# A change to a kernel

A Trainium2 kernel in Tile. Each change is traced through the code before it is run; then its result is given, and at the end why.

## The inputs

From the reference program:

~~~python
D_MODEL = 2048
BATCH = 1
SEQ = 128
DEPTH = 1
DEC_BATCH = 1
DEC_SEQ = 256
PAST_LEN = 128
GRID_W = 64
HEAD_DIM = 128
W_A = D_MODEL // 4
W_B = D_MODEL // 4
W_C = D_MODEL // 4
W_D = D_MODEL // 4
N_HEADS_A = W_A // HEAD_DIM
N_HEADS_B = W_B // HEAD_DIM
N_GROUPS_D = 4
GROUP_D = W_D // N_GROUPS_D
POOL_WINDOWS = (2, 4, 8, 16)
CHUNK_A = 64
CHUNK_B = 128
CONV_W = 3
D_FF = 5632
EPS = 1e-6
SPLIT_SIZES = (W_A,) * 5 + (W_B,) * 2 + (W_C,) * 3 + (W_D,)
D_IN = sum(SPLIT_SIZES)
SPLIT_POINTS = [int(v) for v in np.cumsum(SPLIT_SIZES)[:-1]]
kernel_name = 'hymba_style_diffusion_hgrn2_sgu_conv_pool_step'
_first_inputs = setup_inputs
_narrow_inputs = setup_inputs
~~~

The reference program's inputs, by name, type and shape:

~~~text
x_prompt: float32 [1, 128, 2048]
x_sample: float32 [1, 256, 2048]
c: float32 [1, 2048]
state_hgrn: float32 [1, 1, 2, 4, 128, 128]
c_ctx: float32 [2048]
w_ada: float32 [1, 2048, 12288]
b_ada: float32 [1, 12288]
norm_mix: float32 [1, 2048]
norm_ffn: float32 [1, 2048]
w_in: float32 [1, 2048, 5632]
lb_logits: float32 [1, 2, 512]
hgrn_norm: float32 [1, 512]
sgu_norm: float32 [1, 512]
w_sgu: float32 [1, 4, 128, 128]
b_sgu: float32 [1, 4, 128]
w_conv_c: float32 [1, 3, 512]
w_pool: float32 [1, 4, 128, 128]
pool_scale: float32 [1, 512]
w_out: float32 [1, 2048, 2048]
w_up: float32 [1, 2048, 11264]
w_conv_ffn: float32 [1, 3, 11264]
w_down: float32 [1, 5632, 2048]
norm_final: float32 [2048]
~~~

## The kernel

This version passes the check below.

~~~python
import numpy as np
import concourse.bass as bass
import concourse.tile as tile
from concourse import mybir
from concourse._compat import with_exitstack
F32 = mybir.dt.float32
F32R = mybir.dt.float32r
U8 = mybir.dt.uint8
AF = mybir.ActivationFunctionType
ALU = mybir.AluOpType
PSUM = bass.MemoryType.PSUM
P = 128
D = 2048
KD = D // P
T = 384
TP = 128
TS = 256
NG = 3
D_FF = 5632
GRID_W = 64
EPS = 1e-6
RANGES = ((0, TP, 0), (TP, T, 1))
WINDOWS = (2, 4, 8, 16)
LEVELS = (1, 2, 4, 8, 16, 32, 64)
PAD = 8
PW = PAD + TP + 2 * PAD + TS + PAD
OFF = (PAD, PAD + TP + 2 * PAD)
W_V, W_GBV, W_U, W_DX, W_CC, W_CH, W_CB, W_H0 = range(8)
N_WIN = 11
DUOS = ((W_V, W_GBV), (W_U, W_DX))
ROUNDS = ((0, 2), (2, 6), (6, 16))
ADA_PE = ((3, (0, 1)), (4, (0,)))
ADA_LAST = (4, (1,))
ADA_HELD = 8
ADA_DVE = ((2, (0, 1, 2, 3)), (5, (0, 1, 2, 3)))
START = ((), ((1,), (2,)), ((3, 4), (5, 6), (7,)))
WARM = (6, 8)
START_DVE = (3,)
RATE2 = 1.1
PARTS = ((0, 16), (16, 14), (30, 14))
SMALLS = (
    ("c", 32), ("norm_mix", 16), ("norm_ffn", 16), ("norm_final", 16), ("b_ada", 96),
    ("hgrn_norm", 4), ("sgu_norm", 4), ("pool_scale", 4), ("lb", 8),
    ("wcc", 12), ("wcf", 264),
)
T_DMA = 1.46
TABLES = (AF.Silu, AF.Sigmoid, AF.Gelu_apprx_tanh, AF.Exp, AF.Sqrt)
T_MM = 0.165
T_MM512 = 0.218
class Engine:
    def __init__(self, eng, pipe, key, fixed, slow, fast, quick):
        self._e, self._p, self._k = eng, pipe, key
        self._f, self._s, self._q, self._quick = fixed, slow, fast, quick
    table = None
    def __getattr__(self, name):
        f = getattr(self._e, name)
        if name == "dma_start":
            return f
        rate = self._q if name in self._quick else self._s
        def call(*args, **kw):
            out = kw["out"] if "out" in kw else args[0]
            n = 1
            for d in out.shape[1:]:
                n *= d
            cost = self._f + rate * n
            if name == "activation":
                cost += 0.09 * any(not isinstance(kw.get(x, 0.0), float) for x in ("scale", "bias"))
                func = kw.get("func", args[2])
                if func in TABLES and func != self.table:
                    self.table, cost = func, cost + 1.28
            self._p.book(self._k, cost)
            return f(*args, **kw)
        return call
class Pipe:
    def __init__(self, nc, pools, look_dma, look_split, backlog):
        self.nc = nc
        self.V = Engine(nc.vector, self, "d", 0.075, 1.04e-3, 0.52e-3, ("tensor_copy", "tensor_scalar"))
        self.S = Engine(nc.scalar, self, "a", 0.1, 0.83e-3, 0.83e-3, ())
        self.pools = pools
        self.LD, self.LS = look_dma, look_split
        self.backlog = backlog
        self.chunks = []
        self.threads = []
        self.now = 0.0
        self.clock = {"d": 0.0, "a": 0.0, "q": 12.0}
        self.end = 0.0
    def add(self, **chunk):
        self.chunks.append(dict(chunk, n=len(self.chunks)))
    def book(self, key, cost):
        self.clock[key] = max(self.clock[key], self.now) + cost
        self.end = max(self.end, self.clock[key])
    def dma(self, c):
        raw = self.pools[self.home(c)].tile([P, 1024], F32, tag="raw", name="raw")
        self.nc.sync.dma_start(raw, c["src"])
        c["raw"] = raw
        self.clock["q"] = max(self.clock["q"], self.now) + T_DMA
        c["there"] = self.clock["q"] + 2.0
    until = 0
    def home(self, c):
        if c.get("spare") is not None:
            return "spare"
        if "home" not in c:
            c["home"] = "pairs" if self.turn % 9 % 2 and c["n"] < self.until else "raw"
            self.turn += 1
        return c["home"]
    turn = 0
    def split(self, c):
        if not c.get("split", True):
            return 0
        def gen():
            c["hi"] = self.pools["hi"].tile([P, 1024], F32R, tag="hi", name="whi")
            c["lo"] = self.pools["lo"].tile([P, 1024], F32R, tag="lo", name="wlo")
            self.S.copy(c["hi"], c["raw"])
            yield
            self.V.tensor_sub(c["lo"], c["raw"], c["hi"].bitcast(F32))
        c["gen"] = gen()
        self.threads.insert(sum(t[0] in self.splits for t in self.threads), [c["gen"], c["there"]])
        self.splits.append(c["gen"])
        return 1
    splits = []
    hold = True
    def spawn(self, gen, delay=0.0):
        self.threads.append([gen, self.clock[delay] + 0.1 if isinstance(delay, str) else self.now + delay])
    def start(self, gen):
        self.spawn(gen)
        self.step(self.threads[-1])
    def step(self, th):
        self.end = self.now
        try:
            wait = next(th[0])
        except StopIteration:
            self.threads.remove(th)
            if th[0] in self.splits:
                self.splits.remove(th[0])
            return False
        th[1] = self.clock[wait] + 0.1 if isinstance(wait, str) else max(self.end, self.now) + (wait or 0.1)
        return True
    def run_threads(self):
        for th in list(self.threads):
            own = th[0] in self.splits
            if own and self.hold:
                continue
            while th in self.threads and th[1] <= self.now and (own or max(self.clock["d"], self.clock["a"]) - self.now < self.backlog):
                self.step(th)
    def finish(self, gen=None):
        while True:
            left = [th for th in self.threads if gen is None or th[0] is gen]
            if not left:
                return
            for th in left:
                while self.step(th):
                    pass
    def run(self):
        n = len(self.chunks)
        nxt, ahead, loaded = 0, 0, 0
        for c in sorted((c for c in self.chunks if "early" in c), key=lambda c: c["early"]):
            self.dma(c)
        for i in range(-1, n):
            while loaded < n:
                if "early" in self.chunks[loaded]:
                    loaded += 1
                    continue
                first = self.chunks[loaded].get("spare")
                if first is not None and i < first:
                    break
                if first is None:
                    home = self.home(self.chunks[loaded])
                    if sum(c.get("home") == home for c in self.chunks[i + 1:loaded]) >= self.LD[home]:
                        break
                self.dma(self.chunks[loaded])
                loaded += 1
            while nxt < loaded and ahead < self.LS + (i >= 0):
                ahead += self.split(self.chunks[nxt])
                nxt += 1
            if i < 0:
                continue
            c = self.chunks[i]
            ahead -= c.get("split", True)
            if c.get("pre"):
                c["pre"]()
            if self.now < c["there"]:
                self.now = c["there"]
                self.run_threads()
            if c.get("gen"):
                self.finish(c["gen"])
            for cost in c["mm"](c):
                self.now += cost
                self.run_threads()
            self.chunks[i] = c = {"spare": c.get("spare"), "home": c.get("home")}
@with_exitstack
def trunk(ctx, tc, a, o):
    nc = tc.nc
    const = ctx.enter_context(tc.tile_pool(name="const", bufs=1))
    wp = ctx.enter_context(tc.tile_pool(name="wp", bufs=1))
    sp = ctx.enter_context(tc.tile_pool(name="sp", bufs=20))
    hp = ctx.enter_context(tc.tile_pool(name="hp", bufs=1))
    tmp = ctx.enter_context(tc.tile_pool(name="tmp", bufs=2))
    psa = ctx.enter_context(tc.tile_pool(name="psa", bufs=5, space=PSUM))
    psm = ctx.enter_context(tc.tile_pool(name="psm", bufs=3, space=PSUM))
    class WPool:
        def __init__(self, bufs):
            self.bufs = bufs
        def tile(self, *args, **kw):
            return wp.tile(*args, bufs=self.bufs, **kw)
    class Spare:
        def tile(self, shape, dtype, tag, name):
            return sp.tile(shape, dtype, tag="s", name=name)
    class Pairs:
        def tile(self, shape, dtype, tag, name):
            return big(name)
    pipe = Pipe(nc, {"spare": Spare(), "pairs": Pairs(), "raw": WPool(5), "hi": WPool(3), "lo": WPool(3)}, {"raw": 5, "pairs": 4}, 2, 2.5)
    V, S, G, PE, SY = pipe.V, pipe.S, nc.gpsimd, nc.tensor, nc.sync
    def slot(name, dtype=F32, shape=(P, 4, T)):
        return sp.tile(list(shape), dtype, tag="s", name=name)
    def row_tile(name):
        return tmp.tile([P, T], F32, name=name, tag="t", bufs=3)
    def wide(name):
        return hp.tile([P, 512], F32, name=name, tag="v2", bufs=4)
    def pair(name):
        return big(name)[:, 0:2 * T].rearrange("p (i t) -> p i t", i=2)
    def big(name):
        return hp.tile([P, 1024], F32, name=name, tag="kq", bufs=4)
    def acc(name):
        return psa.tile([P, 512], F32, tag="acc", name=name)
    def misc(name):
        return psm.tile([P, 512], F32, tag="m", name=name)
    def pe(cost, out, *args, **kw):
        PE.matmul(out, *args, **kw)
        pipe.now += cost
    n_small = sum(n for _, n in SMALLS)
    x = [slot(f"x{i}") for i in range(4)]
    sm = const.tile([P, n_small], F32, name="sm")
    posr = const.tile([P, 32], F32, name="posr")
    pos = wide("pos")
    misc_c = const.tile([P, 2 * P], F32, name="misc_c")
    def load_x(i, t, q):
        q.dma_start(t, a["xT"][i * 512:(i + 1) * 512].rearrange("(k p) t -> p k t", p=P))
    load_x(0, x[0], SY)
    SY.dma_start(posr, a["pos_r"].rearrange("p k c -> p (k c)"))
    SY.dma_start(sm, a["smalls"])
    S.dma_start(misc_c, a["misc"])
    load_x(1, x[1], SY)
    S.dma_start(pos, a["pos_c"].rearrange("p k c -> p (k c)"))
    load_x(2, x[2], SY)
    load_x(3, x[3], SY)
    ident = misc_c[:, 0:P]
    ones = misc_c[:, P:2 * P]
    one1 = misc_c[:, P:P + 1]
    at, off = {}, 0
    for name, n in SMALLS:
        at[name] = sm[:, off:off + n]
        off += n
    cvec = at["c"].rearrange("p (k v) -> p k v", v=2)
    b_ada = at["b_ada"].rearrange("p (i k) -> p i k", k=KD)
    wcc = at["wcc"].rearrange("p (m w) -> p m w", w=3)
    wcf = at["wcf"].rearrange("p (m w) -> p m w", w=3)
    eps = const.tile([P, 1], F32, name="eps")
    G.memset(eps, EPS)
    warm = const.tile([P, 1], F32, name="warm")
    mhalf = const.tile([P, 4], F32, name="mhalf")
    G.memset(mhalf, -0.5)
    masks = const.tile([P, 8, P], U8, name="masks")
    mix = {}
    sqacc = const.tile([P, T], F32, name="sqacc")
    mods = const.tile([P, 6, KD, 2], F32, name="mods")
    def late_constants():
        lower_bounds()
        for i in range(2):
            m = wide("mload")
            G.dma_start(m, a["masks"][:, 512 * i:512 * (i + 1)])
            V.tensor_copy(masks[:, 4 * i:4 * i + 4].rearrange("p l t -> p (l t)"), m)
    def mixer_weights():
        t = slot("mixw", shape=(P, 12, P))
        mix["wsT"], mix["wpl"], mix["bsg"] = t[:, 0:4], t[:, 4:8], t[:, 8:12]
        G.dma_start(mix["wsT"], a["w_sguT"].rearrange("h s p -> s h p"))
        G.dma_start(mix["wpl"], a["w_pool"].rearrange("g i o -> i g o"))
        G.dma_start(mix["bsg"], a["b_sgu"].rearrange("(o n) -> o n", o=1).to_broadcast([P, 512]).rearrange("q (h p) -> q h p", h=4))
    def mixer_state():
        mix["st0"] = slot("st0", shape=(P, 8, P))
        G.dma_start(mix["st0"], a["state"].rearrange("d h k v -> k (d h) v"))
    lb8 = at["lb"]
    lbt = const.tile([P, 4, 8], F32, name="lbt")
    lb, omlb = lbt[:, 0], lbt[:, 1]
    def lower_bounds():
        V.tensor_max(lbt[:, 0], lb8, lb8)
        V.tensor_sub(lbt[:, 1], lb8, lbt[:, 0])
        S.activation(lbt[:, 2], lbt[:, 1], AF.Exp)
        V.reciprocal(lbt[:, 3], lbt[:, 2])
        V.tensor_mul(lbt[:, 2], lbt[:, 2], lbt[:, 3])
        V.tensor_sub(lb, lbt[:, 2], lbt[:, 2])
        V.tensor_scalar(out=omlb, in0=lb, scalar1=-1.0, scalar2=1.0, op0=ALU.mult, op1=ALU.add)
    pick = const.tile([P, 64], F32, name="pick")
    G.memset(pick, 0.0)
    G.memset(pick[:, 31:32], 1.0)
    svp = const.tile([P, 64], F32, name="svp")
    V.memset(svp, 0.0)
    sv = svp[:, 0:2 * KD].rearrange("p (k v) -> p k v", v=2)
    S.activation(sv, cvec, AF.Silu)
    S.activation(warm, eps, AF.Sqrt)
    def mean_square_rows(ps, sq):
        for g in range(NG):
            pe(0.21, ps[:, g:g + 1], sq[:, g * P:(g + 1) * P], one1, start=True, stop=True)
    def rstd_of(ps, n, count, name):
        r = tmp.tile([P, n], F32, name=f"{name}_r")
        V.tensor_scalar(out=r, in0=ps[:, 0:n], scalar1=1.0 / count, scalar2=EPS, op0=ALU.mult, op1=ALU.add)
        q = tmp.tile([P, n], F32, name=f"{name}_q")
        G.tensor_tensor(out=q, in0=r, in1=mhalf[:, 0:n], op=ALU.pow)
        return q
    def diags(q):
        out = []
        for g in range(NG):
            dg = tmp.tile([P, P], F32, name="dg", bufs=3)
            V.tensor_scalar(out=dg, in0=ident, scalar1=q[:, g:g + 1], scalar2=None, op0=ALU.mult)
            out.append(dg)
        return out
    def broadcast_rows(dst, dgs):
        for g in range(NG):
            pe(0.22, dst[:, g * P:(g + 1) * P], ones, dgs[g], start=True, stop=True)
    bc1 = tmp.tile([P, T], F32, name="bc1", bufs=1)
    def add_pos(xt, i, pos, posr):
        lat = xt[:, :, TP:T].rearrange("p k (r c) -> p k r c", c=GRID_W)
        if i < 2:
            add = posr[:, 16 * i:16 * i + 16].rearrange("p (k c) -> p k c", c=4).unsqueeze(3).to_broadcast([P, 4, 4, GRID_W])
        else:
            add = pos[:, 256 * (i - 2):256 * (i - 1)].rearrange("p (k c) -> p k c", c=GRID_W).unsqueeze(2).to_broadcast([P, 4, 4, GRID_W])
        for k in range(4):
            V.tensor_add(lat[:, k], lat[:, k], add[:, k])
    n1 = {}
    def input_squares(i):
        add_pos(x[i], i, pos, posr)
        n1[i] = slot("sq0")
        for k in range(0, 4, 2):
            S.activation(n1[i][:, k:k + 2], x[i][:, k:k + 2], AF.Square)
    def keep_warm(n):
        ps = misc("ps_warm")
        for _ in range(n):
            PE.matmul(ps[:, 0:2 * P], ident, misc_c, start=True, stop=True)
    def input_pairs(i):
        V.tensor_add(n1[i][:, 0:2], n1[i][:, 0:2], n1[i][:, 2:4])
    def input_sums(i):
        if i == 0:
            n1["ps"] = misc("ps_n1")
        for k in range(2):
            PE.matmul(n1["ps"][:, 0:T], ones, n1[i][:, k], start=i == 0 and k == 0, stop=i == 3 and k == 1)
    def input_norm():
        v1 = row_tile("v1")
        S.activation(v1, n1["ps"][:, 0:T], AF.Sqrt, bias=eps, scale=1.0 / D)
        V.reciprocal(bc1, v1)
    def columns(ps, n, place):
        tr = tmp.tile([P, 8, 32], F32, name="tr")
        V.transpose(tr[:, 0:n].rearrange("p j c -> p (j c)"), ps[:, 0:32 * n])
        j0 = 0
        for i, k0, m in place:
            dst = mods[:, i, k0:k0 + m]
            V.tensor_add(dst, tr[:, j0:j0 + m, 0:2], b_ada[:, i, k0:k0 + m].unsqueeze(2).to_broadcast([P, m, 2]))
            if i in (1, 4):
                nm = at["norm_mix" if i == 1 else "norm_ffn"][:, k0:k0 + m]
                V.scalar_tensor_tensor(out=dst, in0=dst, scalar=1.0, in1=nm.unsqueeze(2).to_broadcast([P, m, 2]), op0=ALU.add, op1=ALU.mult)
            j0 += m
    ada_ps = {}
    def ada_pe(src, key, k0, nk, place, then=None):
        w = 256 // nk
        def mm(c):
            if k0 == 0:
                ada_ps[key] = misc("ps_ada")
            ps = ada_ps[key]
            raw = c["raw"].rearrange("p (k s n) -> p k s n", k=nk, s=4)
            for k in range(k0, k0 + nk):
                for s in range(4):
                    PE.matmul(ps[32 * s:32 * s + 32, 0:w], svp[:, 2 * k:2 * k + 32], raw[:, k - k0, s], start=k == 0, stop=k == KD - 1, tile_position=(0, 32 * s))
                yield 0.07 + w * 0.00167
            if k0 + nk == KD:
                def later():
                    columns(ada_ps.pop(key), w // 32, place)
                    yield
                    if then:
                        then()
                pipe.spawn(later(), 0.2)
        return dict(src=src, mm=mm, split=False)
    def ada_mod_pe(i, halves=(0, 1)):
        return [ada_pe(a["w_ada_pe"][i - 2, h, k], (i, h), k, 1, [(i, 8 * h, 8)]) for h in halves for k in range(KD)]
    ada_acc, pending, ada_done = {}, [], {}
    def ada_dve(src, key, k2, place, then=None):
        def mm(c):
            raw = c["raw"].rearrange("p (k n) -> p k n", k=2)
            if k2 == 0:
                while len(pending) > 1:
                    pipe.finish(pending.pop(0))
                ada_acc[key] = [wide("aacc0"), wide("aacc1")]
            t = ada_acc[key]
            for kk in range(2):
                k = 2 * k2 + kk
                for v in range(2):
                    if k == 0:
                        V.tensor_scalar(out=t[v], in0=raw[:, kk], scalar1=sv[:, k, v:v + 1], scalar2=None, op0=ALU.mult)
                    else:
                        V.scalar_tensor_tensor(out=t[v], in0=raw[:, kk], scalar=sv[:, k, v:v + 1], in1=t[v], op0=ALU.mult, op1=ALU.add)
            if k2 == 7:
                def later():
                    ps = misc("ps_mod")
                    for v in range(2):
                        for s in range(4):
                            PE.matmul(ps[32 * s:32 * s + 32, 0:P], pick[:, 31 - v:63 - v], t[v][:, s * P:(s + 1) * P], start=v == 0, stop=v == 1, tile_position=(0, 32 * s))
                    pipe.now += 0.56
                    yield 0.4
                    columns(ps, 4, place)
                    yield
                    if then:
                        then()
                pending.append(later())
                ada_done[key] = pending[-1]
                pipe.spawn(pending[-1], "d")
            yield 0.0
        return dict(src=src, mm=mm, split=False)
    def ada_mod_dve(i, q4s):
        return [ada_dve(a["w_ada_dve"][i - 2, q4, k2], (i, q4), k2, [(i, 4 * q4, 4)]) for q4 in q4s for k2 in range(8)]
    def mm_a(out, wh, wl, xh, xl, first, last):
        PE.matmul(out, wh, xh, start=first, stop=False)
        PE.matmul(out, wh, xl, start=False, stop=False)
        PE.matmul(out, wl, xh, start=False, stop=last)
    def mm_b(out, xh, xl, wh, wl, first, last):
        PE.matmul(out, xh, wh, start=first, stop=False)
        PE.matmul(out, xh, wl, start=False, stop=False)
        PE.matmul(out, xl, wh, start=False, stop=last)
    def split_affine(src, hi, lo, A, B, bc):
        t = row_tile("ht")
        V.tensor_mul(t, src, bc)
        yield
        for t0, t1, v in RANGES:
            S.activation(t[:, t0:t1], t[:, t0:t1], AF.Identity, scale=A[:, v:v + 1], bias=B[:, v:v + 1])
        S.copy(hi, t)
        yield
        V.tensor_sub(lo, t, hi.bitcast(F32))
    hh, hl = [None] * 4, [None] * 4
    def h_slots(i, name):
        hh[i] = slot(f"{name}h{i}", F32R)
        hl[i] = slot(f"{name}l{i}", F32R)
    h_done, h_queue, h_workers = set(), [], []
    def h_worker():
        while h_queue:
            yield from h_make(h_queue.pop(0))
        h_workers.pop()
    def h_make(j):
        if j % 4 == 0:
            h_slots(j // 4, "h")
        parts = split_affine(x[j // 4][:, j % 4], hh[j // 4][:, j % 4], hl[j // 4][:, j % 4], mods[:, 1, j], mods[:, 0, j], bc1)
        if j == 0:
            yield next(parts)
            pipe.hold = False
            pipe.finish(pipe.splits[0])
        yield from parts
        h_done.add(j)
    z = {}
    yh, yl = [None] * 4, [None] * 4
    def y_slots(i):
        yh[i] = slot(f"yh{i}", F32R)
        yl[i] = slot(f"yl{i}", F32R)
    def need_h(n):
        while not all(k in h_done for k in range(n)):
            for th in list(pipe.threads):
                if th in pipe.threads and th[0] not in pipe.splits:
                    pipe.step(th)
    def win_shape(grp):
        return (NG, 512) if grp in (W_V, W_GBV) else (4, T)
    def win_product(grp, out, m, k, hi, lo, first, last):
        w = slice(m * P, (m + 1) * P)
        xh, xl = hh[k // 4][:, k % 4], hl[k // 4][:, k % 4]
        if grp in (W_V, W_GBV):
            mm_b(out, xh[:, w], xl[:, w], hi, lo, first, last)
            return 3 * T_MM512
        mm_a(out[:, 0:T], hi[:, w], lo[:, w], xh, xl, first, last)
        return 3 * T_MM
    def win_duo(i, k):
        def mm(c):
            need_h(k + 1)
            for n, grp in enumerate(DUOS[i]):
                n_acc, width = win_shape(grp)
                if k == 0:
                    z[grp] = slot(f"z{grp}", shape=(P, n_acc, width))
                for m in range(n_acc):
                    t = acc("acc0")
                    s = slice(512 * n, 512 * n + 512)
                    yield win_product(grp, t, m, k, c["hi"][:, s], c["lo"][:, s], True, True)
                    (ev_add if k else ev_first)(z[grp], m, t[:, 0:width])
        return dict(src=a["w_in_1"][i, k], mm=mm)
    def win_group(grp, rnd, evac):
        k_lo, k_hi = ROUNDS[rnd]
        n_acc, width = win_shape(grp)
        accs = []
        out = []
        for k0 in range(k_lo, k_hi, 2):
            def pre(k0=k0):
                if rnd < 2 or grp == 0:
                    need_h(k0 + 2)
                if rnd == 2 and k0 == k_lo:
                    if grp == 0:
                        mixer_weights()
                    if grp == W_CC:
                        late_constants()
                    if grp == W_H0:
                        mixer_state()
            def mm(c, k0=k0):
                if k0 == k_lo:
                    accs.extend(acc(f"acc{m}") for m in range(n_acc))
                    if rnd == 0:
                        z[grp] = slot(f"z{grp}", shape=(P, n_acc, width))
                hi = c["hi"].rearrange("p (k n) -> p k n", k=2)
                lo = c["lo"].rearrange("p (k n) -> p k n", k=2)
                for m in range(n_acc):
                    for kk in range(2):
                        yield win_product(grp, accs[m], m, k0 + kk, hi[:, kk], lo[:, kk], k0 + kk == k_lo, k0 + kk == k_hi - 1)
                    if k0 + 2 == k_hi:
                        evac(z[grp], m, accs[m][:, 0:width])
            out.append(dict(src=a["w_in"][grp, k0 // 2], mm=mm, pre=pre))
        return out
    def ev_first(zt, m, t):
        S.copy(zt[:, m], t)
    def ev_add(zt, m, t):
        V.tensor_add(zt[:, m], t, zt[:, m])
    def ev_gbv(zt, m, t):
        ev_add(zt, m, t)
        if m == NG - 1:
            pipe.spawn(sgu_norm(zt), "d")
    def sgu_norm(zt):
        ms = tmp.tile([P, 4], F32, name="ms")
        for g in range(NG):
            S.activation(zt[:, g], zt[:, g], AF.Gelu_apprx_tanh)
            yield False
        for g in range(NG):
            S.activation(wide("junk"), zt[:, g], AF.Square, accum_out=ms[:, g:g + 1])
            yield False
        yield "a"
        q = rstd_of(ms, NG, 512, "sg")
        yield 0.9
        for g in range(NG):
            S.activation(zt[:, g], zt[:, g], AF.Copy, scale=q[:, g:g + 1])
            yield False
    def ev_u(zt, m, t):
        ev_add(zt, m, t)
        if m == 3:
            pipe.spawn(sgu(zt), "d")
    def sgu(u):
        for h in range(4):
            S.activation(u[:, h], u[:, h], AF.Gelu_apprx_tanh)
            yield False
        gb = z.pop(W_GBV)
        for h in range(4):
            ps = misc("ps_sgu")
            for g in range(NG):
                pe(0.22, ps[:, g * P:(g + 1) * P], gb[:, g, h * P:(h + 1) * P], mix["wsT"][:, h], start=True, stop=True)
            yield
            t = row_tile("sgt").rearrange("p (g t) -> p g t", g=NG)
            V.scalar_tensor_tensor(out=t, in0=ps[:, 0:T].rearrange("p (g t) -> p g t", g=NG), scalar=at["sgu_norm"][:, h:h + 1],
                                   in1=mix["bsg"][:, h].unsqueeze(1).to_broadcast([P, NG, P]), op0=ALU.mult, op1=ALU.add)
            V.tensor_mul(u[:, h], t.rearrange("p g t -> p (g t)"), u[:, h])
            yield
    def ev_dx(zt, m, t):
        ev_add(zt, m, t)
        if m == 3:
            pipe.spawn(pool(z.pop(W_DX)), "d")
    def pool(d):
        inv = slot("inv")
        G.dma_start(inv.rearrange("p m t -> p (m t)"), a["invcnt"].rearrange("(o n) -> o n", o=1).to_broadcast([P, 4 * T]))
        yield 3.0
        y_slots(3)
        for m in range(4):
            w = WINDOWS[m]
            pad = wide("padx")
            G.memset(pad[:, 0:PW], 0.0)
            for (t0, t1, v) in RANGES:
                S.copy(pad[:, OFF[v]:OFF[v] + t1 - t0], d[:, m, t0:t1])
            yield
            cur, nxt, step = pad, wide("pads"), 1
            while step < w:
                n = PW - 2 * step + 1
                V.tensor_add(nxt[:, 0:n], cur[:, 0:n], cur[:, step:step + n])
                cur, nxt, step = nxt, cur, 2 * step
                yield
            for (t0, t1, v) in RANGES:
                s0 = OFF[v] - w // 2
                V.tensor_mul(nxt[:, t0:t1], cur[:, s0:s0 + t1 - t0], inv[:, m, t0:t1])
            V.tensor_sub(d[:, m], nxt[:, 0:T], d[:, m])
            yield
            ps = misc("ps_pool")
            pe(0.65, ps[:, 0:T], mix["wpl"][:, m], d[:, m], start=True, stop=True)
            sc = at["pool_scale"][:, m:m + 1]
            S.activation(yh[3][:, m], ps[:, 0:T], AF.Identity, scale=sc)
            yield
            V.scalar_tensor_tensor(out=yl[3][:, m], in0=ps[:, 0:T], scalar=sc, in1=yh[3][:, m].bitcast(F32), op0=ALU.mult, op1=ALU.subtract)
            yield
    def conv3(dst, src, w, m):
        for (t0, t1, v) in RANGES:
            V.scalar_tensor_tensor(out=dst[:, t0 + 1:t1], in0=src[:, t0:t1 - 1], scalar=w[:, m, 0:1], in1=dst[:, t0 + 1:t1], op0=ALU.mult, op1=ALU.add)
            V.scalar_tensor_tensor(out=dst[:, t0:t1 - 1], in0=src[:, t0 + 1:t1], scalar=w[:, m, 2:3], in1=dst[:, t0:t1 - 1], op0=ALU.mult, op1=ALU.add)
    def ev_ch(zt, m, t):
        ev_add(zt, m, t)
        V.tensor_mul(z[W_CC][:, m], z[W_CC][:, m], zt[:, m])
        S.activation(zt[:, m], z[W_CC][:, m], AF.Copy, scale=wcc[:, m, 1:2])
        if m == 3:
            pipe.spawn(conv(z[W_CC], zt), "a")
    def conv(cc, yc):
        for m in range(4):
            conv3(yc[:, m], cc[:, m], wcc, m)
            yield
        z.pop(W_CC)
    def ev_cb(zt, m, t):
        ev_add(zt, m, t)
        if m == 3:
            def mul():
                yc = z[W_CH]
                for m in range(4):
                    V.tensor_mul(yc[:, m], yc[:, m], zt[:, m])
                    yield
                z.pop(W_CB)
            pipe.spawn(mul(), "d")
    def ev_head(zt, m, t, hd):
        ev_add(zt, m, t)
        if m == 3:
            pipe.spawn(hgrn(zt, hd), "d")
    so = o["state"]
    def hgrn(zt, hd):
        z.pop(W_H0 + hd)
        vt, st0 = z[W_V], mix["st0"]
        Q, F, B = zt[:, 0], zt[:, 1], zt[:, 2]
        for d, y in enumerate((F, B)):
            S.activation(y, y, AF.Sigmoid)
        yield False
        for d, y in enumerate((F, B)):
            c = 4 * d + hd
            S.activation(y, y, AF.Identity, scale=omlb[:, c:c + 1], bias=lb[:, c:c + 1])
        S.activation(zt[:, 3], zt[:, 3], AF.Silu)
        yield
        wk = slot("hw")
        Vf, Vb, Uf, Ub = wk[:, 0], wk[:, 1], wk[:, 2], wk[:, 3]
        kq = pair("kq")
        KM, QM = kq[:, 0], kq[:, 1]
        S.activation(Vf, F, AF.Copy, scale=-1.0, bias=1.0)
        S.activation(Vb, B, AF.Copy, scale=-1.0, bias=1.0)
        V.tensor_mul(Uf, Q, F)
        V.tensor_mul(Ub, Q, B)
        yield
        V.tensor_add(KM, Vf, Vb)
        yield
        sc = Q.rearrange("p (g t) -> p g t", g=NG)
        def products(km, qm):
            ps = misc("ps_sc")
            for g in range(NG):
                s = slice(g * P, (g + 1) * P)
                pe(0.22, ps[:, s], km[:, s], qm[:, s], start=True, stop=True)
            return ps
        def merge(ps, lev):
            V.copy_predicated(sc, masks[:, lev].unsqueeze(1).to_broadcast([P, NG, P]), ps[:, 0:T].rearrange("p (g t) -> p g t", g=NG))
        def halves(ap, b):
            v = ap.rearrange("p (n two b) -> p n two b", two=2, b=b)
            return v[:, :, 0], v[:, :, 1]
        ps = products(KM, Q)
        yield
        merge(ps, 7)
        yield
        for lev, b in enumerate(LEVELS):
            n = T // (2 * b)
            (vf0, _), (_, vb1) = halves(Vf, b), halves(Vb, b)
            (_, uf1), (ub0, _) = halves(Uf, b), halves(Ub, b)
            (k0, k1), (q0, q1) = halves(KM, b), halves(QM, b)
            S.copy(k0, vf0)
            S.copy(k1, vb1)
            S.copy(q0, ub0)
            S.copy(q1, uf1)
            yield
            ps = products(KM, QM)
            (tf0, tf1), (tb0, tb1) = [[t[:, :, 0:1] for t in halves(y, b)] for y in (F, B)]
            V.tensor_mul(uf1, uf1, tf0.to_broadcast([P, n, b]))
            V.tensor_mul(vf0, vf0, tf1.to_broadcast([P, n, b]))
            V.tensor_mul(ub0, ub0, tb1.to_broadcast([P, n, b]))
            V.tensor_mul(vb1, vb1, tb0.to_broadcast([P, n, b]))
            V.tensor_mul(tf0, tf0, tf1)
            V.tensor_mul(tb0, tb0, tb1)
            yield
            merge(ps, lev)
            yield
        pt = misc("ps_vt")
        for i, (vv, g) in enumerate(((Vf, 0), (Vb, 0), (Vf, 1), (Vb, 2))):
            PE.transpose(pt[:, i * P:(i + 1) * P], vv[:, g * P:(g + 1) * P], ident)
        pipe.now += 0.8
        vT = wide("vT")
        S.copy(vT, pt)
        yield
        pS = misc("ps_st")
        for i, g in enumerate((0, 0, 1, 2)):
            pe(0.22, pS[:, i * P:(i + 1) * P], vT[:, i * P:(i + 1) * P], vt[:, g, hd * P:(hd + 1) * P], start=True, stop=True)
        sn = wide("sn")
        S.copy(sn[:, 0:2 * P], pS[:, 0:2 * P])
        G.dma_start(so[0:2, hd].rearrange("d k v -> k d v"), sn[:, 0:2 * P].rearrange("p (d v) -> p d v", d=2))
        yield
        for d, (tt, g) in enumerate(((F, 1), (B, 2))):
            V.scalar_tensor_tensor(out=sn[:, (2 + d) * P:(3 + d) * P], in0=st0[:, 4 * d + hd], scalar=tt[:, g * P:g * P + 1],
                                   in1=pS[:, (2 + d) * P:(3 + d) * P], op0=ALU.mult, op1=ALU.add)
        yield
        po = misc("ps_o")
        for g in range(NG):
            s = slice(g * P, (g + 1) * P)
            parts = [(vt[:, g, hd * P:(hd + 1) * P], sc[:, g])]
            if g == 1:
                parts += [(st0[:, hd], Uf[:, s]), (sn[:, 3 * P:4 * P], Ub[:, s])]
            if g == 2:
                parts += [(sn[:, 2 * P:3 * P], Uf[:, s]), (st0[:, 4 + hd], Ub[:, s])]
            for i, (l, r) in enumerate(parts):
                pe(0.22, po[:, s], l, r, start=i == 0, stop=i == len(parts) - 1)
        osb, o2 = KM, QM
        S.activation(o2, po[:, 0:T], AF.Square)
        S.copy(osb, po[:, 0:T])
        yield
        pm = misc("ps_ms")
        mean_square_rows(pm, o2)
        yield
        qn = rstd_of(pm, NG, P, "hg")
        yield 0.8
        dgs = diags(qn)
        yield
        pb = misc("ps_bc")
        broadcast_rows(pb, dgs)
        if yh[0] is None:
            y_slots(0)
        V.tensor_mul(osb, osb, zt[:, 3])
        yield
        V.scalar_tensor_tensor(out=osb, in0=osb, scalar=at["hgrn_norm"][:, hd:hd + 1], in1=pb[:, 0:T], op0=ALU.mult, op1=ALU.mult)
        yield
        S.copy(yh[0][:, hd], osb)
        yield
        V.tensor_sub(yl[0][:, hd], osb, yh[0][:, hd].bitcast(F32))
    def merge_streams(main, side, rate):
        due, side = 0.0, list(side)
        for c in main:
            pipe.add(**c)
            due += rate
            while side and due >= count(side[:1]):
                due -= count(side[:1])
                add_all(side.pop(0))
        return side
    def count(side):
        return sum(len(c) if isinstance(c, tuple) else 1 for c in side)
    def add_all(c):
        for b in c if isinstance(c, tuple) else (c,):
            pipe.add(**b)
    def pairs(cs):
        return [tuple(cs[i:i + 2]) for i in range(0, len(cs), 2)]
    def rounds(rnd, evac):
        if rnd:
            return [c for g in range(N_WIN) for c in win_group(g, rnd, evac)]
        out = [c for g in range(N_WIN) if g not in sum(DUOS, ()) for c in win_group(g, rnd, evac)]
        out.insert(1, win_duo(0, 1))
        out.insert(3, win_duo(1, 1))
        return out
    def make_h(js):
        h_queue.extend(js)
        for _ in range(min(2 - len(h_workers), len(js))):
            h_workers.append(1)
            pipe.spawn(h_worker())
    def ada_first(j):
        place = [(0, j, 1), (1, j, 1)]
        return [dict(ada_pe(a["w_ada_0"][j, k4], (0, -j), 4 * k4, 4, place, lambda: make_h((j,))), spare=-1) for k4 in range(4)]
    def ada_start(j2):
        def then():
            make_h((2 * j2, 2 * j2 + 1))
        place = [(0, 2 * j2, 2), (1, 2 * j2, 2)]
        if j2 in START_DVE:
            return [ada_dve(a["w_ada_1"][j2 - 1, k2], (0, j2), k2, place, then) for k2 in range(8)]
        return [ada_pe(a["w_ada_1"][j2 - 1, k2], (0, j2), 2 * k2, 2, place, then) for k2 in range(8)]
    def two_by_two(j2):
        cs = ada_start(j2)
        if j2 in START_DVE:
            return [cs[i:i + 2] for i in range(0, 8, 2)]
        return [[c] for c in pairs(cs)]
    for rnd, (k0, k1) in enumerate(ROUNDS):
        ada = [c for j2s in START[rnd] for cs in zip(*[two_by_two(j2) for j2 in j2s]) for b in cs for c in b]
        if rnd == 0:
            t0, t1, d0, d1 = ada_first(0), ada_first(1), win_duo(0, 0), win_duo(1, 0)
            for i, c in enumerate(t0 + [d0, t1[0], d1] + t1[1:]):
                c["early"] = i
            side = t0 + [d0] + t1 + [d1]
        else:
            main = rounds(rnd - 1, ev_first if rnd == 1 else ev_add)
            side = merge_streams(main, ada, count(ada) / (len(main) - 1.0))
        for c in side:
            add_all(c)
    evs = {W_V: ev_add, W_GBV: ev_gbv, W_U: ev_u, W_DX: ev_dx, W_CC: ev_add, W_CH: ev_ch, W_CB: ev_cb}
    last = []
    for g in range(N_WIN):
        if g == W_CB:
            before = len(last)
        last += win_group(g, 2, evs.get(g) or (lambda zt, m, t, hd=g - W_H0: ev_head(zt, m, t, hd)))
    side_dve = [c for i, q4s in ADA_DVE if i == 2 for c in ada_mod_dve(i, q4s)]
    side_pe = [c for i, hs in ADA_PE for c in ada_mod_pe(i, hs)]
    side_pe, held = side_pe[:-ADA_HELD], side_pe[-ADA_HELD:]
    mixed, side_pe = [], pairs(side_pe)
    while side_dve or side_pe:
        mixed += side_dve[:2] + side_pe[:1]
        side_dve, side_pe = side_dve[2:], side_pe[1:]
    mark = last[before]
    side2 = merge_streams(last, mixed, RATE2)
    pipe.until = next(i for i, c in enumerate(pipe.chunks) if c["mm"] is mark["mm"])
    x2, sq_left, FF = [None] * 4, [], {}
    def load_pos():
        P2["pos"] = wide("pos2")
        G.dma_start(P2["pos"], a["pos_c"].rearrange("p k c -> p (k c)"))
    P2 = {}
    def x_pos(i):
        add_pos(x2[i], i, P2["pos"], posr)
        yield
    def residual(t, m, gi):
        pipe.finish(ada_done[gi, m // 4])
        if gi == 2:
            pipe.finish(P2[m // 4])
        for t0, t1, v in RANGES:
            V.scalar_tensor_tensor(out=x2[m // 4][:, m % 4, t0:t1], in0=t[:, t0:t1], scalar=mods[:, gi, m, v:v + 1],
                                   in1=x2[m // 4][:, m % 4, t0:t1], op0=ALU.mult, op1=ALU.add)
    def squares(m):
        def gen():
            xt = x2[m // 4][:, m % 4]
            if m == 0:
                S.activation(sqacc, xt, AF.Square)
                return
            sq = row_tile("sq")
            S.activation(sq, xt, AF.Square)
            yield
            V.tensor_add(sqacc, sqacc, sq)
            sq_left.pop()
        if m:
            sq_left.append(m)
        pipe.spawn(gen(), "d")
    def split_y(i, src):
        y_slots(i)
        for m in range(4):
            S.copy(yh[i][:, m], src[:, m])
            yield
            V.tensor_sub(yl[i][:, m], src[:, m], yh[i][:, m].bitcast(F32))
    def wout_group(q4, ks, first, last):
        accs = []
        out = []
        for n, k0 in enumerate(ks):
            def pre(n=n):
                if first and q4 == 0:
                    if n == 0:
                        for i, src in ((2, W_CH), (1, W_U)):
                            P2["y", i] = split_y(i, z.pop(src))
                            pipe.spawn(P2["y", i])
                        load_pos()
                    if n in (2, 4):
                        pipe.finish(P2["y", 3 - n // 2])
                if first and n == 2:
                    x2[q4] = slot(f"xr{q4}")
                    load_x(q4, x2[q4], G)
                    P2[q4] = x_pos(q4)
                    pipe.spawn(P2[q4], 6.0)
                if last and q4 == 0 and n == 0:
                    pipe.finish()
                    z.pop(W_V)
            def mm(c, n=n, k0=k0):
                if n == 0:
                    accs.extend(acc(f"acc{m}") for m in range(4))
                hi = c["hi"].rearrange("p (k n) -> p k n", k=2)
                lo = c["lo"].rearrange("p (k n) -> p k n", k=2)
                for m in range(4):
                    w = slice(m * P, (m + 1) * P)
                    for kk in range(2):
                        k = k0 + kk
                        mm_a(accs[m][:, 0:T], hi[:, kk, w], lo[:, kk, w], yh[k // 4][:, k % 4], yl[k // 4][:, k % 4],
                             n == 0 and kk == 0, n == len(ks) - 1 and kk == 1)
                        yield 3 * T_MM
                    if n == len(ks) - 1:
                        residual(accs[m], 4 * q4 + m, 2)
                        if last:
                            squares(4 * q4 + m)
            out.append(dict(src=a["w_out"][q4, k0 // 2], mm=mm, pre=pre))
        return out
    main = [c for q4 in range(4) for c in wout_group(q4, (12, 14, 8, 10, 4, 6), True, False)]
    side2 = merge_streams(main, side2, count(side2) / 22.0)
    for c in side2:
        add_all(c)
    room = len(pipe.chunks)
    for q4 in range(4):
        for c in wout_group(q4, (0, 2), False, True):
            pipe.add(**c)
    last_mm = pipe.chunks[-1]["mm"]
    def then_norm(c):
        yield from last_mm(c)
        FF["norm"] = norm_h2()
        pipe.spawn(FF["norm"])
    pipe.chunks[-1]["mm"] = then_norm
    for c in held + ada_mod_pe(*ADA_LAST):
        pipe.add(**dict(c, spare=room))
    gh, gl = {}, {}
    def norm_rows():
        while sq_left:
            yield 0.3
        ps = misc("ps_n2")
        mean_square_rows(ps, sqacc)
        yield 0.3
        q = rstd_of(ps, NG, D, "n2")
        yield 0.9
        dgs = diags(q)
        yield
        bc = misc("ps_bc2")
        broadcast_rows(bc, dgs)
        yield 0.2
        S.copy(bc1, bc[:, 0:T])
        FF["bc"] = bc, bc1
    def norm_h2():
        h_done.clear()
        yield from norm_rows()
        bc_ps, bc = FF["bc"]
        def rest(k0):
            for k in range(k0, KD, 2):
                if hh2[k // 4] is None:
                    h_slots(k // 4, "h2")
                    hh2[k // 4] = True
                yield from split_affine(x2[k // 4][:, k % 4], hh[k // 4][:, k % 4], hl[k // 4][:, k % 4], mods[:, 4, k], mods[:, 3, k], bc_ps[:, 0:T] if k < 2 else bc)
                h_done.add(k)
        hh2 = [None] * 4
        for k0 in range(2):
            pipe.spawn(rest(k0))
    def g_slots(n):
        for i in range((n + 3) // 4):
            gh[i] = slot(f"gh{i}", F32R)
            gl[i] = slot(f"gl{i}", F32R)
    def up_group(part, i):
        b0, kb = PARTS[part][0] + 2 * i, 2 * i
        accs = []
        out = []
        for k2 in range(8):
            def pre(k2=k2):
                if k2 == 0 and i == 0:
                    if part == 0:
                        pipe.finish(FF["norm"])
                    g_slots(PARTS[part][1])
                if part == 0 and i == 0:
                    need_h(min(2 * k2 + 4, KD))
            def mm(c, k2=k2):
                if k2 == 0:
                    accs.extend([acc("acc0"), None, acc("acc2"), None])
                    accs[1], accs[3] = acc("acc1"), acc("acc3")
                hi = c["hi"].rearrange("p (k n) -> p k n", k=2)
                lo = c["lo"].rearrange("p (k n) -> p k n", k=2)
                for m in (0, 2, 1, 3):
                    w = slice(m * P, (m + 1) * P)
                    for kk in range(2):
                        k = 2 * k2 + kk
                        mm_a(accs[m][:, 0:T], hi[:, kk, w], lo[:, kk, w], hh[k // 4][:, k % 4], hl[k // 4][:, k % 4], k == 0, k == KD - 1)
                        yield 3 * T_MM
                    if k2 == 7 and m >= 2:
                        pipe.start(glu(accs[m - 2][:, 0:T], accs[m][:, 0:T], b0 + m - 2, kb + m - 2))
            out.append(dict(src=a["w_up"][b0 // 2, k2], mm=mm, pre=pre))
        return out
    def glu(av, ag, blk, kb):
        p, c = pair("glu"), pair("up")
        yv, yg, cv, cg = p[:, 0], p[:, 1], c[:, 0], c[:, 1]
        S.copy(cv, av)
        S.copy(cg, ag)
        S.activation(yg, cg, AF.Copy, scale=wcf[:, 44 + blk, 1:2])
        S.activation(yv, cv, AF.Copy, scale=wcf[:, blk, 1:2])
        yield
        conv3(yg, cg, wcf, 44 + blk)
        yield
        S.activation(yg, yg, AF.Silu)
        conv3(yv, cv, wcf, blk)
        yield
        V.tensor_mul(yv, yv, yg)
        yield
        S.copy(gh[kb // 4][:, kb % 4], yv)
        yield
        V.tensor_sub(gl[kb // 4][:, kb % 4], yv, gh[kb // 4][:, kb % 4].bitcast(F32))
        yield
    def down_group(part, q4):
        b0, n = PARTS[part]
        accs = []
        out = []
        for k2 in range(n // 2):
            def pre(k2=k2):
                if q4 == 0 and k2 == n // 2 - 1:
                    pipe.finish()
            def mm(c, k2=k2):
                if k2 == 0:
                    accs.extend(acc(f"acc{m}") for m in range(4))
                hi = c["hi"].rearrange("p (k n) -> p k n", k=2)
                lo = c["lo"].rearrange("p (k n) -> p k n", k=2)
                for m in range(4):
                    w = slice(m * P, (m + 1) * P)
                    for kk in range(2):
                        k = 2 * k2 + kk
                        mm_a(accs[m][:, 0:T], hi[:, kk, w], lo[:, kk, w], gh[k // 4][:, k % 4], gl[k // 4][:, k % 4], k == 0, k == n - 1)
                        yield 3 * T_MM
                    if k2 == n // 2 - 1:
                        residual(accs[m], 4 * q4 + m, 5)
                        if part == len(PARTS) - 1:
                            squares(4 * q4 + m)
            out.append(dict(src=a["w_down"][q4, b0 // 2 + k2], mm=mm, pre=pre))
        return out
    g2 = [c for i, q4s in ADA_DVE if i == 5 for c in ada_mod_dve(i, q4s)]
    for part, (b0, n) in enumerate(PARTS):
        ups = [c for i in range(n // 2) for c in up_group(part, i)]
        if part == 0:
            for c in ups[:8]:
                pipe.add(**c)
            ups = ups[8:]
        g2 = merge_streams(ups, g2, 0.6)
        for q4 in range(4):
            for c in down_group(part, q4):
                pipe.add(**c)
    keep_warm(WARM[0])
    for i in range(4):
        input_squares(i)
        if i:
            input_pairs(i - 1)
            input_sums(i - 1)
    input_pairs(3)
    input_sums(3)
    input_norm()
    pipe.chunks[4]["pre"] = lambda: (keep_warm(WARM[1]), need_h(1))
    pipe.run()
    pipe.finish()
    for _ in norm_rows():
        pass
    bc_ps, bc = FF["bc"]
    for m in range(KD):
        xt = x2[m // 4][:, m % 4]
        V.scalar_tensor_tensor(out=xt, in0=xt, scalar=at["norm_final"][:, m:m + 1], in1=bc_ps[:, 0:T] if m == 0 else bc, op0=ALU.mult, op1=ALU.mult)
        if m % 2 == 1:
            SY.dma_start(o["yT"][(m - 1) * P:(m + 1) * P].rearrange("(k p) t -> p k t", p=P), x2[m // 4][:, m % 4 - 1:m % 4 + 1])
def _constants():
    f32 = np.float32
    quarter = D // 4
    freq = np.exp(-np.log(f32(10000.0)) * np.arange(quarter, dtype=f32) / f32(quarter)).astype(f32)
    r = np.arange(TS // GRID_W, dtype=f32)[None, :] * freq[:, None]
    c = np.arange(GRID_W, dtype=f32)[None, :] * freq[:, None]
    pr = np.concatenate([np.sin(r), np.cos(r)], 0).astype(f32)
    pc = np.concatenate([np.sin(c), np.cos(c)], 0).astype(f32)
    s, t = np.arange(P)[:, None], np.arange(P)[None, :]
    masks = np.zeros((P, 8, P), f32)
    for i, b in enumerate(LEVELS):
        masks[:, i] = (s // (2 * b) == t // (2 * b)) & (s // b != t // b)
    masks[:, 7] = s == t
    inv = np.zeros((4, T), f32)
    for m, w in enumerate(WINDOWS):
        for t0, t1, _ in RANGES:
            n = t1 - t0
            pos = np.arange(n)
            cnt = np.clip(pos + w // 2, 0, n) - np.clip(pos - w // 2, 0, n)
            inv[m, t0:t1] = f32(1.0) / cnt.astype(f32)
    mi = np.zeros((P, 2 * P), f32)
    mi[:, 0:P] = np.eye(P)
    mi[:, P:2 * P] = 1.0
    def tiles(v):
        return np.ascontiguousarray(v.reshape(8, P, -1).transpose(1, 0, 2))
    return {"pos_r": tiles(pr), "pos_c": tiles(pc), "masks": masks.reshape(P, 8 * P), "invcnt": inv.reshape(-1), "misc": mi}
def _chunks(w, nk, cols):
    k = w.shape[0] // P
    out = []
    for cs in cols:
        g = np.concatenate([w[:, c0:c1] for c0, c1 in cs], 1)
        out.append(g.reshape(k // nk, nk, P, -1).transpose(0, 2, 1, 3).reshape(k // nk, P, -1))
    return np.stack(out)
def _weights(i):
    def cut(n, width, base=0):
        return [[(base + c, base + c + width)] for c in range(0, n, width)]
    def strips(nk, cols, tiles):
        c = _chunks(wa, nk, cols)
        return c.reshape(*c.shape[:3], nk, tiles, 4, 32).swapaxes(4, 5).reshape(c.shape)
    wa, wi, wo, wu, wd = (np.asarray(i[n])[0] for n in ("w_ada", "w_in", "w_out", "w_up", "w_down"))
    q, v, ff, fb, g, u, gbv, cb, cc, ch, dx = (512 * n for n in range(11))
    win = [[(c, c + 512)] for c in (v, gbv, u, dx, cc, ch, cb)]
    win += [[(c + h * P, c + (h + 1) * P) for c in (q, ff, fb, g)] for h in range(4)]
    up = [[(b, b + 256), (D_FF + b, D_FF + b + 256)] for b in range(0, D_FF, 256)]
    return {
        "w_ada_0": strips(4, [[(s * D + j, s * D + j + P) for s in range(2)] for j in (0, P)], 2),
        "w_ada_1": strips(2, [[(s * D + j, s * D + j + 256) for s in range(2)] for j in range(256, D, 256)], 4),
        "w_ada_pe": np.stack([strips(1, cut(D, 1024, m * D), 8) for m in range(2, 6)]),
        "w_ada_dve": np.stack([strips(2, cut(D, 512, m * D), 4) for m in range(2, 6)]),
        "w_in_1": _chunks(wi[:2 * P], 1, [win[g] + win[h] for g, h in DUOS]),
        "w_in": _chunks(wi, 2, win),
        "w_out": _chunks(wo, 2, cut(D, 512)),
        "w_up": _chunks(wu, 2, up),
        "w_down": _chunks(wd, 2, cut(D, 512)),
    }
def _layout(i):
    def col(v):
        v = np.asarray(v).reshape(-1)
        return v.reshape(-1, P).T
    xT = np.concatenate([np.asarray(i["x_prompt"])[0], np.asarray(i["x_sample"])[0]], 0).T
    cc = np.stack([np.asarray(i["c_ctx"]), np.asarray(i["c"])[0]], -1)
    parts = {
        "c": cc.reshape(KD, P, 2).transpose(1, 0, 2).reshape(P, 32),
        "norm_mix": col(i["norm_mix"]), "norm_ffn": col(i["norm_ffn"]), "norm_final": col(i["norm_final"]),
        "b_ada": col(i["b_ada"]), "hgrn_norm": col(i["hgrn_norm"]), "sgu_norm": col(i["sgu_norm"]),
        "pool_scale": col(i["pool_scale"]), "lb": col(i["lb_logits"]),
        "wcc": np.asarray(i["w_conv_c"])[0].reshape(3, 4, P).transpose(2, 1, 0).reshape(P, 12),
        "wcf": np.asarray(i["w_conv_ffn"])[0].reshape(3, 88, P).transpose(2, 1, 0).reshape(P, 264),
    }
    sm = np.concatenate([parts[n] for n, _ in SMALLS], 1)
    out = {
        "smalls": sm, "xT": xT,
        "state": np.asarray(i["state_hgrn"])[0, 0],
        "w_sguT": np.asarray(i["w_sgu"])[0].transpose(0, 2, 1),
        "b_sgu": np.asarray(i["b_sgu"]).reshape(-1),
        "w_pool": np.asarray(i["w_pool"])[0],
    }
    out.update(_weights(i))
    out.update(_constants())
    return {n: np.ascontiguousarray(v) for n, v in out.items()}
def kernel(**inputs):
    import concourse.bacc as bacc
    from concourse.bass_utils import run_bass_kernel_spmd
    nc = bacc.Bacc("TRN2", target_bir_lowering=False, num_devices=1)
    arrays = _layout(inputs)
    ins = {n: nc.dram_tensor(f"in_{n}", v.shape, mybir.dt.from_np(v.dtype), kind="ExternalInput").ap() for n, v in arrays.items()}
    outs = {
        "yT": nc.dram_tensor("out_yT", (D, T), F32, kind="ExternalOutput").ap(),
        "state": nc.dram_tensor("out_state", (2, 4, P, P), F32, kind="ExternalOutput").ap(),
    }
    with tile.TileContext(nc) as tc, tc.manual_schedule():
        trunk(tc, ins, outs)
    r = run_bass_kernel_spmd(nc, [{f"in_{n}": v for n, v in arrays.items()}], core_ids=[0])
    got = r.results[0]
    y = got["out_yT"].T
    st = got["out_state"]
    return (np.ascontiguousarray(y[:TP])[None], np.ascontiguousarray(y[TP:])[None], st.reshape(1, 1, 2, 4, P, P))
~~~

## The check

Each version is built for the chip and then run in the instruction-level simulator with its race detector on. The run must end, and the outputs must be finite and agree with the reference within bounds. A version can fail by a data race, a semaphore race, a deadlock, NaN or inf, wrong values, a read of memory that it has not written, or a refusal by the build. The simulator fills memory that was never written with NaN and refuses most reads of bytes that still belong to an earlier tile. Tile gives a tile its slot at its first write; tiles of one tag take their slots in the order in which the code first writes them, while other ready work may be reordered; a deadlock over slots is found when the kernel is built.

## Change 1, to the kernel above

~~~diff
--- before.py
+++ after.py
@@ -887,7 +887,9 @@
         FF["norm"] = norm_h2()
         pipe.spawn(FF["norm"])
     pipe.chunks[-1]["mm"] = then_norm
-    for c in held + ada_mod_pe(*ADA_LAST):
+    for c in held:
+        pipe.add(**c)
+    for c in ada_mod_pe(*ADA_LAST):
         pipe.add(**dict(c, spare=room))
     gh, gl = {}, {}
     def norm_rows():
~~~

### Trace

1. The diff has one hunk. Before it, `held + ada_mod_pe(*ADA_LAST)` were all added with `spare=room`. Now the 8 held chunks carry no `spare`, and only the 16 `ADA_LAST` chunks do. Touched: the home of the 8 raw tiles (tag "raw", 5 buffers, instead of tag "s"), their load times, the load times of later chunks, and through these the trace order of writes to and reads of `mods`.

2. Who are the chunks? `side_pe` ends with (4, half 0), so `held` is k = 8..15 of that half. It completes `mods[:, 4, 0:8]`. `ADA_LAST = (4, (1,))` writes `mods[:, 4, 8:16]`. No other line writes row 4 of `mods`.

3. Do shape and home fit? `Pipe.home` gives "raw" because `c["n"] < self.until` is false this late. The raw tile is [P, 1024] F32 in both pools, `ada_pe` views it alike, and `split=False` skips hi/lo. Other `ada_pe` chunks already take this path, so operands are legal and space does not grow.

4. Load order, with r = room: wout is r..r+7, held r+8..r+15, ADA_LAST r+16..r+31, w_up from r+32. At most 5 raw tiles are in lookahead. At i = r+3 chunk r+8 loads, at r+7 chunk r+12, at r+8 chunk r+13, at r+10 chunk r+15. Only then does `loaded` reach the 16 spare chunks. Previously all 24 were loaded at i = r+2, when r+7 had been loaded.

5. Could slots deadlock? The 16 spares are first written before the h2 slots, as before. With four `x2` tiles they make 20, and PE frees spares in order without needing h2. The raw slots are freed by the ACT and DVE splits of earlier wout chunks, or by the PE matmuls of earlier held chunks. That question closes.

6. Who holds the h2 reads back? `rest` reads `mods[:, 4, k]` in `S.activation(... scale=A[:, v:v + 1] ...)`. No `ada_done` or `finish` covers this read; `ada_pe` does not register in `ada_done`. Only the modelled clock decides whether `columns` is traced before the read. Tile's dependencies follow trace order, so a read traced before the write waits for nothing.

7. Old clock, with T0 the end of r+7. The spares were queued about 24 µs before T0 (six chunks of 8 × 0.495). The last arrives near 1.46 × 25 + 2 ≈ 38.5, which is T0+14.7, so half 1 is written near T0+15.5. The norm chain ends near T0+6.3. Each `rest` worker then needs one DVE step and one ACT step (about 1.12 µs) per k, rounded up to checkpoints, or about 3 µs per pair. k = 8 is reached near T0+19, after the write.

8. New clock, first half. r+13 is queued at T0 and arrives at T0+3.46, r+14 at 4.92, r+15 at 6.38. Its `later()` is due near 7.74. The norm finishes near 7.54 and spawns both `rest` workers. At 7.84 each worker traces only its `tensor_mul` and yields; `later()` then runs `columns`. The first scale read comes at the next step. So k = 0..7 close, narrowly.

9. New clock, second half. After r+15 the queue clock is T0+4.38. Sixteen spares at 1.46 µs bring it to T0+27.7, with the last arrival at about 29.7. `columns` for `mods[:, 4, 8:16]` comes after 30.4.

10. When does `rest` reach k = 8? It starts at 7.84 and has four pairs to do at about 3 to 3.5 µs each, so near T0+20 to T0+22. During these waits `run_threads` is called at each arrival and each yield, about every 0.5 to 1 µs. w_up arrives only after 31, so its splits do not slow ACT. The `backlog` of 2.5 is not the limit, because each step waits for its own op. The read of `mods[:, 4, 8]` is therefore traced some 8 µs before its writer.

11. Consequence: `mods` is a const tile with its own slot, so these bytes belong to no earlier tile. They were never written and hold NaN. The `Identity` activation takes that NaN as scale, and hh/hl become NaN for k = 8 and some following k. The up projection then spreads it to every accumulator and to `yT`.

12. Ranking: the early read for k = 8 upward has a large margin in the traced clock and is fixed at build. Slots, shapes and the first half close. The forecast is NaN arising from the never-written half of row 4 of `mods`; naming it an unwritten read is the near alternative.

Verdict before the run: it produces NaN or inf (chance of passing: 10 in 100).

### Result

The version read memory that it had not written, or went out of bounds.

~~~text
RuntimeError: Attempt to read data for sbuf tensor mods_101 (id: 19) accessed memory that's uninitialized
~~~

## Trying a fix

Steps 10 and 11 found this: the message's mods_101 (id 19) is the const tile `mods`, whose row 4 half 1 is read untraced by its writer `columns`. `rest` must wait for each half's write, because `ada_pe` registers nothing; the same guard covers step 8's narrow first half.

~~~diff
--- before.py
+++ after.py
@@ -358,5 +358,5 @@
                 V.scalar_tensor_tensor(out=dst, in0=dst, scalar=1.0, in1=nm.unsqueeze(2).to_broadcast([P, m, 2]), op0=ALU.add, op1=ALU.mult)
             j0 += m
-    ada_ps = {}
+    ada_ps, ada_ready = {}, set()
     def ada_pe(src, key, k0, nk, place, then=None):
         w = 256 // nk
@@ -373,4 +373,5 @@
                 def later():
                     columns(ada_ps.pop(key), w // 32, place)
+                    ada_ready.add(key)
                     yield
                     if then:
@@ -914,4 +915,6 @@
         def rest(k0):
             for k in range(k0, KD, 2):
+                while (4, k // 8) not in ada_ready:
+                    yield
                 if hh2[k // 4] is None:
                     h_slots(k // 4, "h2")
~~~

Each `scale` read of row 4 is now traced after its half's `columns`, so Tile orders it. The waiting generator holds no new tile. The main risk is an endless build loop, but `need_h` also steps `later()`, and the bare `pipe.finish()` calls fall before the workers start or after they end. The 20 shared slots still hold 4 x2, 8 h2 and 8 g tiles. A shifted trace order hiding a slot deadlock is the remaining risk. Chance of passing: 90 in 100.

The patched version passed the check.

The run confirms that the guarded version passes; it was not run on a chip. The patch cures the fault: each half's `columns` is emitted before `rest` reads row 4, and the held chunks still carry no `spare`. Row 3 needs no guard, since the bare `pipe.finish()` at chunk `room` completes its `later()` first. No run tested the first half's wait alone.

## Why change 1 failed

The deciding rule comes from the code and Tile's tracking: it orders a read only after writes already emitted, so a read emitted before its writer does not wait for that writer. Before the change these reads were protected by early loading alone, through `spare=room` on all 24 chunks. A chip would be harmed: the scale would be whatever bytes SBUF held.

The trace in hindsight. The predicted cause was right; the predicted symptom was not. Steps 6, 9 and 10 decided it: no guard but the clock, last arrival 27.74 + 2 = 29.74, and k = 8 read some 8 µs or more earlier.

Step 11's "The `Identity` activation takes that NaN as scale", "hh/hl become NaN for k = 8 and some following k" and "The up projection then spreads it to every accumulator and to `yT`" did not happen: the simulator refused the read of `mods` itself. Step 12's "The forecast is NaN" missed for the same reason; its "near alternative", the unwritten read, is what the message reports.

Step 8's close of k = 0..7 rests on a narrow margin in estimated times. The message gives no column, so the failing run leaves that doubt open; the patched version guards both halves and no longer depends on it.

To carry over. When a change moves loads or chunks in a kernel whose emission order follows a modelled clock, check each consumer for an explicit wait on its producer. Without one, recompute when both are emitted, since Tile orders a read only after writes already emitted.
